# A change to a kernel

A Trainium2 kernel in raw Bass. Each change is traced through the code before it is run; then its result is given, and at the end why.

## The inputs

From the reference program:

~~~python
D_MODEL = 1024
BATCH = 1
SEQ = 256
DEPTH = 2
HGRN_HEADS = 4
HGRN_DIM = 128
HGRN_WIDTH = HGRN_HEADS * HGRN_DIM
RET_HEADS = 4
RET_DIM = 128
RET_WIDTH = RET_HEADS * RET_DIM
SWA_Q_HEADS = 8
SWA_KV_HEADS = 2
SWA_DIM = 64
SWA_Q_WIDTH = SWA_Q_HEADS * SWA_DIM
SWA_KV_WIDTH = SWA_KV_HEADS * SWA_DIM
WINDOW = 128
SWA_BLOCK = 128
N_BRANCHES = 3
CHUNK = 64
ROPE_THETA = 10000.0
N_MEM = 256
X_HEADS = 4
X_DIM = D_MODEL // X_HEADS
PEER_HEADS = 8
PEER_N_KEYS = 128
PEER_N_EXPERTS = PEER_N_KEYS * PEER_N_KEYS
PEER_TOPK = 16
PEER_QDIM = 256
PEER_HALF = PEER_QDIM // 2
PEER_TOK_BLOCK = 128
EPS = 1e-6
NEG_BIG = -1e30
TINY = 1e-30
IN_SIZES = (HGRN_WIDTH,) * 4 + (RET_WIDTH,) * 4 + (SWA_Q_WIDTH, SWA_KV_WIDTH, SWA_KV_WIDTH, N_BRANCHES * D_MODEL)
IN_COLS = int(sum(IN_SIZES))
IN_SPLITS = tuple(int(c) for c in np.cumsum(IN_SIZES)[:-1])
kernel_name = 'hybrid_hgrn2_retnet_swa_peer'
_drawn_inputs = setup_inputs
def setup_inputs(seed: int = 0) -> dict:
    key = jax.random.key(seed)
    ks = jax.random.split(key, 24)
    f32 = jnp.float32
    nrm = lambda k, shape, scale: jax.random.normal(k, shape, f32) * scale
    gain = lambda k, shape: 1.0 + 0.02 * jax.random.normal(k, shape, f32)
    offset = jax.random.randint(ks[2], (BATCH, 1), 0, 4096, dtype=jnp.int32)
    positions = offset + jnp.arange(SEQ, dtype=jnp.int32)[None, :]
    return {
        'x': nrm(ks[0], (BATCH, SEQ, D_MODEL), 1.0),
        'mem': nrm(ks[1], (BATCH, N_MEM, D_MODEL), 1.0),
        'positions': positions,
        'ln_mix': gain(ks[3], (DEPTH, D_MODEL)),
        'w_in': nrm(ks[4], (DEPTH, D_MODEL, IN_COLS), D_MODEL ** -0.5),
        'lb_param': nrm(ks[5], (DEPTH, HGRN_WIDTH), 1.0),
        'hgrn_norm': gain(ks[6], (DEPTH, HGRN_WIDTH)),
        'swa_sinks': nrm(ks[7], (DEPTH, SWA_Q_HEADS), 0.5),
        'w_br_hgrn': nrm(ks[8], (DEPTH, HGRN_WIDTH, D_MODEL), HGRN_WIDTH ** -0.5),
        'w_br_ret': nrm(ks[9], (DEPTH, RET_WIDTH, D_MODEL), RET_WIDTH ** -0.5),
        'w_br_swa': nrm(ks[10], (DEPTH, SWA_Q_WIDTH, D_MODEL), SWA_Q_WIDTH ** -0.5),
        'w_out': nrm(ks[11], (DEPTH, D_MODEL, D_MODEL), D_MODEL ** -0.5),
        'ln_xq': gain(ks[12], (DEPTH, D_MODEL)),
        'ln_xkv': gain(ks[13], (DEPTH, D_MODEL)),
        'w_xq': nrm(ks[14], (DEPTH, D_MODEL, D_MODEL), D_MODEL ** -0.5),
        'w_xk': nrm(ks[15], (DEPTH, D_MODEL, D_MODEL), D_MODEL ** -0.5),
        'w_xv': nrm(ks[16], (DEPTH, D_MODEL, D_MODEL), D_MODEL ** -0.5),
        'w_xo': nrm(ks[17], (DEPTH, D_MODEL, D_MODEL), D_MODEL ** -0.5),
        'ln_ffn': gain(ks[18], (DEPTH, D_MODEL)),
        'peer_wq': nrm(ks[19], (DEPTH, D_MODEL, PEER_HEADS * PEER_QDIM), D_MODEL ** -0.5),
        'peer_keys': nrm(ks[20], (DEPTH, 2, PEER_HEADS, PEER_N_KEYS, PEER_HALF), PEER_HALF ** -0.5),
        'peer_u': nrm(ks[21], (DEPTH, PEER_N_EXPERTS, D_MODEL), D_MODEL ** -0.5),
        'peer_v': nrm(ks[22], (DEPTH, PEER_N_EXPERTS, D_MODEL), PEER_HEADS ** -0.5),
        'ln_final': gain(ks[23], (D_MODEL,)),
    }
def setup_inputs(seed=0):
    import zlib
    import numpy as np
    out = dict(_drawn_inputs(seed))
    spreads = {}
    factors = {'swa_sinks': 4.165, 'ln_xq': 3.651, 'ln_xkv': 3.042, 'ln_final': 2.904}
    for name, (base, spread) in spreads.items():
        noise = np.random.default_rng([zlib.crc32(name.encode()), seed]).standard_normal(out[name].shape)
        drawn = base * np.exp(spread * noise) if base else spread * noise
        out[name] = jnp.asarray(drawn.astype(out[name].dtype))
    for name, factor in factors.items():
        out[name] = (out[name] * factor).astype(out[name].dtype)
    return out
~~~

## The kernel

This version passes the check below. Parts that the changes do not touch are left out, as marked.

~~~python
from contextlib import ExitStack
import numpy as np
import concourse.bass as bass
from concourse import mybir
ALU = mybir.AluOpType
ACT = mybir.ActivationFunctionType
AX = mybir.AxisListType
F32 = mybir.dt.float32
F32R = mybir.dt.float32r
BF16 = mybir.dt.bfloat16
I32 = mybir.dt.int32
U32 = mybir.dt.uint32
P = 128
D = 1024
KC = D // P
T = 256
NT = T // P
DEPTH = 2
EPS = 1e-6
TINY = 1e-30
NEG_BIG = -1e30
HEADS = 4
# ... lines 23 to 27 left out
NK = 128
SLOTS = 4
AHEAD = 96
BATCH = 4
CHUNK = 16
CHUNKS = T // CHUNK
# ... lines 34 to 44 left out
G_BR0, G_LATE, G_BR1, G_BR2 = 15, 16, 17, 18
G_BR = (G_BR0, G_BR1, G_BR2)
# ... lines 47 to 51 left out
G_TAIL = G_MAIN + N_MAIN
N_TAIL = AHEAD // SLOTS
GROUPS = G_TAIL + N_TAIL
T_RQ, T_RV, T_RG, T_SQ, T_SKV, T_HF, T_HQ, T_HI, T_HG, T_GATE = 0, 8, 10, 14, 18, 20, 24, 28, 30, 34
T_LATE = 58
T_BR = (54, 62, 66)
# ... lines 58 to 60 left out
GATES_OF = (0, KC, 2 * KC)
HALF = 64
LEVELS = (0, 1, 2, 4, 8, 16, 32, 64, 128)
def lay_constants():
# ... lines 65 to 70 left out
    def rotation(dim):
        r = np.zeros((P, P), f)
        for p in range(P):
            half = (p % dim) < dim // 2
# ... lines 75 to 99 left out
def build(nc, a):
    ctx = ExitStack()
    with ctx:
# ... lines 103 to 105 left out
        def sem(name):
            if name not in sems:
                sems[name] = ctx.enter_context(nc.semaphore(name))
            return sems[name]
        x = sb("x", [P, KC, T])
        ring = sb("ring", [P, SLOTS, D])
        w_hi = sb("w_hi", [P, SLOTS, D], F32R)
        w_lo = sb("w_lo", [P, SLOTS, D], F32R)
        h_r = sb("h_r", [P, 2, KC, T], F32R)
        with nc.sbuf_tensor("o_r", [P, 6144], F32R) as o_r:
# ... lines 116 to 118 left out
        ident = sb("ident", [P, P])
# ... lines 120 to 122 left out
        zeros = sb("zeros", [P, P], BF16)
# ... lines 124 to 131 left out
        eps_pair = sb("eps", [P, 2])
        eps, spare = eps_pair[:, 0:1], eps_pair[:, 1:2]
# ... lines 134 to 136 left out
        mx = sb("mx", [P, 8])
        rsum = sb("rsum", [P, 8])
# ... lines 139 to 165 left out
        gates = part(14592, 24, T)
# ... lines 167 to 191 left out
        square = part(14592, KC, T)
# ... lines 193 to 226 left out
        branch_r = [part(0, 3, HEADS, T, of=o_r), part(3072, 3, HEADS, T, of=o_r)]
# ... lines 228 to 232 left out
        hr = [h_r[:, 0], h_r[:, 1]]
        gated_r = [part(0, 2, T, of=o_r), part(512, 2, T, of=o_r)]
        bank = ctx.enter_context(nc.psum_tensor("banks", [P, 8, 512], F32))
# ... lines 236 to 245 left out
        top_p = bank[:, 3, 3 * P + TOPK:3 * P + 2 * TOPK]
        def pair_of(b):
            return bank[:, b, :].rearrange("p (c t) -> p c t", c=2)
# ... lines 249 to 254 stand in the diff
            return bank[:, 4 + n % 2, 0:T]
        def late_scores(i):
            return bank[:, 2 + i % 2, 0:256].rearrange("p (j b m) -> p j b m", j=HEADS * NT, m=LEVELS[i])
        def row_sum(t):
            return bank[:, 2 * t:2 * t + 2, :].rearrange("p b n -> p (b n)")
        def wide_out(n):
            return bank[:, 4 + n % 2, :].rearrange("p (u t) -> p u t", u=2)
        def table_out(parity):
            return pview(6 - 4 * parity, 2, "p (t u b) -> p t u b", t=BATCH, u=2)
# ... lines 264 to 266 left out
        def bc(ap, axis, n):
            s = list(ap.shape)
            s.insert(axis, n)
            return ap.unsqueeze(axis).to_broadcast(s)
        def loaded(eng, g, s):
            eng.wait_ge(sem(f"slot{s}_loaded"), (g + 1) * 16)
        def used(eng, g, s):
            eng.wait_ge(sem(f"slot{s}_used"), g + 2)
        block = ctx.enter_context(nc.Block())
        @block.sync
        def _(sp):
            sp.dma_start(lbp, a["lb"]).then_inc(sem("lb_loaded"), 16)
            sp.dma_start(smalls[:, :, :], a["small"]).then_inc(sem("small_loaded"), 16)
            def load(g, s):
                sp.dma_start(ring[:, s, :], a["stream"][bass.ds(g * SLOTS + s, 1)].rearrange("a p n -> (a p) n")
                             ).then_inc(sem(f"slot{s}_loaded"), 16)
# ... lines 283 to 293 left out
            for l in range(DEPTH):
                def gate_tile(j, parity):
                    sp.wait_ge(sem("multiplied"), l * NK + j * GB - GB)
                    sp.dma_start(gate_tiles[:, parity], a["gates"][:, :, bass.ds(j * GB, GB), :].rearrange("c p b t -> p c b t")
                                 ).then_inc(sem(f"gate{parity}_loaded"), 16)
# ... lines 299 to 303 left out
                for parity in range(2):
                    sp.wait_ge(sem(f"gates_kept{parity}"), l * 128 + 144)
                sp.dma_start(gate_tiles[:, 0], a["gates"][:, :, 0:GB, :].rearrange("c p b t -> p c b t")
                             ).then_inc(sem("gate0_loaded"), 16)
                refills(G_MAIN + 1)
                sp.dma_start(gate_tiles[:, 1], a["gates"][:, :, GB:2 * GB, :].rearrange("c p b t -> p c b t")
                             ).then_inc(sem("gate1_loaded"), 16)
# ... lines 311 to 354 left out
        def _(pe):
# ... lines 356 to 359 left out
            for s in range(SLOTS):
                pe.sem_inc(sem(f"slot{s}_used"), 1)
# ... lines 362 to 378 left out
            def folded_sum(n):
                pe.wait_ge(sem("tiles_folded"), n + 1)
                pe.matmul(bank[:, 6, 0:T], ones[:, :], square[:, 0, :], start=True, stop=True).then_inc(sem("summed"), 1)
            for l in range(DEPTH):
                def ev(name, n=1, per=1):
                    pe.wait_ge(sem(name), l * per + n)
                def settle():
                    pe.sem_inc(sem("pe_settled"), 1)
                def wait_tile(g, s):
                    pe.wait_ge(sem(f"low{s}"), l * GROUPS + g + 1)
                def bank_free(n):
                    pe.wait_ge(sem("bank_free"), l * TILES + n + 1)
                def all_free(n):
                    pe.wait_ge(sem("bank_free"), l * TILES + n + 2)
                def product3(out, lhs, rhs, first, last):
                    pe.matmul(out, lhs[0], rhs[0], start=first, stop=False)
                    pe.matmul(out, lhs[0], rhs[1], start=False, stop=False)
                    return pe.matmul(out, lhs[1], rhs[0], start=False, stop=last)
                def weights(s, k):
                    return [w[:, s, k * P:(k + 1) * P] for w in (w_hi, w_lo)]
                def feature_tile(g, s, n, src, norm=None, pairs=None, parts=None):
                    wait_tile(g, s)
                    bank_free(n)
                    for k in range(KC):
                        if norm is not None:
                            ev("p_ready", norm * SLOTS + k // 2 + 1, 3 * SLOTS)
                        if parts:
                            ev(parts, k + 1, KC)
                        if pairs and k % 2 == 0:
                            ev(pairs, k // 2 + 1, KC // 2)
                        m = product3(tile_out(s), weights(s, k), [v[:, k, :] for v in src], k == 0, k == KC - 1)
                    m.then_inc(sem(f"slot{s}_used"), 1)
                def wide_tile(g, s, n, src, pairs=None):
# ... lines 412 to 419 stand in the diff
                    m.then_inc(sem(f"slot{s}_used"), 1)
                def token_group(g, n, src):
                    for s in range(SLOTS):
                        wait_tile(g, s)
                        for t in range(NT):
                            if s == 0:
                                bank_free(n + t)
                            for c in range(2):
                                k = 2 * s + c
                                m = product3(bank[:, 4 + t, :], [v[:, k, t * P:(t + 1) * P] for v in src],
                                             [w[:, s, c * 512:(c + 1) * 512] for w in (w_hi, w_lo)], k == 0, k == KC - 1)
                            if t:
                                m.then_inc(sem(f"slot{s}_used"), 1)
# ... lines 433 to 465 left out
                for s in range(2, SLOTS):
                    wait_tile(G_SKV, s)
                    pe.sem_inc(sem(f"slot{s}_used"), 1)
# ... lines 469 to 528 left out
                if l == 0:
                    rms_sums(square, KC, sem("mem_squared"), 1, bank[:, 6, 0:T]).then_inc(sem("mem_summed"), 1)
# ... lines 531 to 577 left out
                for q in range(12):
                    feature_tile(G_GATE + 2 + q // SLOTS, q % SLOTS, T_GATE + 8 + q, hr)
                    if q % 3:
                        i = q // 3 * 2 + q % 3
                        if i < 7:
                            level(i)
                        elif i == 7:
                            level_halves()
# ... lines 586 to 600 stand in the diff
                ev("cross_out")
                weighted(hi, recurrent, 6).then_inc(sem("hgrn_summed"), 1)
                all_free(T_LATE)
                group(G_LATE, T_LATE, feature_tile, hr)
# ... lines 605 to 609 left out
                with pe.Fori(0, 2) as i:
                    for s in range(SLOTS):
                        wide_tile(G_OUT + i, s, T_OUT + i * SLOTS + s, h_r, pairs=None if s else "mixed_low")
# ... lines 613 to 651 left out
                def key_scores(i, r):
                    pe.wait_ge(sem("bank_free"), l * TILES + T_WQ + (i * 2 + r + 1) * SLOTS + 2)
# ... lines 654 to 676 left out
                def up(g, s, b, parity):
                    wait_tile(g, s)
                    pe.wait_ge(sem("up_free"), l * NK + b + 1)
                    for k in range(KC):
                        m = product3(tile_out(parity), weights(s, k), [v[:, k, :] for v in hr], k == 0, k == KC - 1)
                    m.then_inc(sem(f"slot{s}_used"), 1)
                def up_wide(g, s, b, parity):
                    wait_tile(g, s)
                    pe.wait_ge(sem("up_free"), l * NK + b + 1)
# ... lines 686 to 689 left out
                    m.then_inc(sem(f"slot{s}_used"), 1)
# ... lines 691 to 717 left out
                        up(G_AHEAD + PURE + (q + 2) // SLOTS + i * (WOVEN // SLOTS), (q + 2) % SLOTS,
                           ALONE + q + i * WOVEN, q)
                for q in range(ALONE + MIXED * WOVEN, AHEAD):
# ... lines 721 to 736 stand in the diff
                                m = pe.matmul(bank[:, 2 * t + half, :], gated_r[v][:, parity, t * P:(t + 1) * P],
# ... lines 738 to 752 stand in the diff
                        for k in range(KC):
                            if k % 4 == 0:
                                ev(f"y_out{t}{k // 4}")
                            m = pe.transpose(bank[:, 4 + k // 2, (k % 2) * T + t * P:(k % 2) * T + (t + 1) * P],
                                             y_rows[:, t, k * P:(k + 1) * P], ident[:, :])
# ... lines 758 to 760 left out
        def _(act):
            def high_part(g, s):
                loaded(act, g, s)
                act.activation(w_hi[:, s, :], ring[:, s, :], ACT.Copy).then_inc(sem(f"high{s}"), 1)
            act.sem_inc(sem("bank_free"), 2)
# ... lines 766 to 769 left out
            for parity in range(2):
                act.sem_inc(sem(f"gates_kept{parity}"), 16)
# ... lines 772 to 777 left out
            def unscaled_high(b, gain):
                for k in (2 * b, 2 * b + 1):
                    act.activation(u_r[0][:, k, :], x[:, k, :], ACT.Copy, scale=gain[:, k:k + 1]).then_inc(sem("u_high"), 1)
# ... lines 781 to 794 left out
            for l in range(DEPTH):
                def ev(name, n=1, per=1):
                    act.wait_ge(sem(name), l * per + n)
                def copied(n):
                    act.wait_ge(sem("bank_free"), l * TILES + n + 2)
                def split_next(g, s):
                    used(act, l * GROUPS + g, s)
                    high_part(l * GROUPS + g + 1, s)
                def parts(src, dst, made, at, per, done):
                    ev(made, at, per)
                    act.activation(dst, src, ACT.Copy).then_inc(sem(done), 1)
# ... lines 806 to 819 left out
                def evac(g, s, dst):
                    used(act, l * GROUPS + g, s)
                    act.activation(dst, tile_out(s).rearrange("p (a t) -> p a t", a=dst.shape[1]), ACT.Copy
                                   ).then_inc(sem("bank_free"), 1)
# ... lines 824 to 839 left out
                def token_half(t, g, n, dst):
# ... lines 841 to 844 left out
                    act.activation(dst(t), bank[:, 4 + t, :], ACT.Copy).then_inc(sem("bank_free"), 1)
# ... lines 846 to 869 left out
                act.activation(rtmp, ro, ACT.Square).then_inc(sem("ret_squared"), 1)
# ... lines 871 to 874 left out
                act.activation(rrms, pview(0, 2, "p (h t) -> p h t", h=HEADS), ACT.Sqrt, bias=eps[:, :],
                               scale=1.0 / P).then_inc(sem("ret_rooted"), 1)
                evac_group(G_HQ, by_feature(hq))
                def window_exp(half, heads=range(4)):
                    ev("win_max", half + 1, 2)
                    for j in heads:
                        for t, (c0, c1) in enumerate(((0, P), (P, 3 * P))):
                            c = j * 2 + t
                            act.activation(wp[:, j, c0:c1], wp[:, j, c0:c1], ACT.Exp, bias=negm[:, c:c + 1],
                                           accum_out=rsum[:, c:c + 1]).then_inc(sem("win_exp"), 1)
# ... lines 885 to 894 left out
                if l == 0:
                    act.wait_ge(sem("mem_loaded"), 16)
                    act.activation(square, mem, ACT.Square).then_inc(sem("mem_squared"), 1)
# ... lines 898 to 947 left out
                gates_on(GATES_OF[0], KC).then_inc(sem("gates_ready"), 1)
                scores_across()
                gates_on(GATES_OF[1], KC).then_inc(sem("gates_ready"), 1)
# ... lines 951 to 957 left out
                act.activation(span.rearrange("p (h t) -> p h t", h=HEADS), ro, ACT.Square
                               ).then_inc(sem("hgrn_squared"), 1)
                for s in range(SLOTS):
                    evac(G_LATE, s, gates[:, GATES_OF[2] + SLOTS + s:GATES_OF[2] + SLOTS + s + 1, :])
                copied(T_LATE + SLOTS)
                gates_on(GATES_OF[2] + SLOTS, SLOTS).then_inc(sem("gates_ready"), 1)
                ev("hgrn_normsum")
                act.activation(rinv[:, :], bank[:, 2, 0:T], ACT.Sqrt, bias=eps[:, :], scale=1.0 / 512
                               ).then_inc(sem("hgrn_rooted"), 1)
                split_next(G_BR1, 0)
# ... lines 968 to 977 stand in the diff
                for k in range(KC):
                    if k < SLOTS:
                        for c in (2 * k, 2 * k + 1):
                            parts(mem[:, c, :], mn_r[0][:, c, :], "mn_made", c + 1, KC, "mn_high")
                    split_next(G_OUT + k // SLOTS, k % SLOTS)
# ... lines 983 to 1002 left out
                for c in range(8):
                    if c == 4:
                        split_next(G_XV, 0)
                    act.activation(xp[:, c, :], xs[:, c, :], ACT.Exp, bias=negm[:, c:c + 1],
                                   scale=(2 * P) ** -0.5, accum_out=rsum[:, c:c + 1]).then_inc(sem("x_exp"), 1)
# ... lines 1008 to 1019 left out
                for i in range(2):
                    for s in range(SLOTS):
                        split_next(G_XO + i, s)
                        k = i * SLOTS + s
                        act.wait_ge(sem("bank_free"), l * TILES + T_XO + k + 3)
# ... lines 1025 to 1047 left out
                def gelu(g, s, parity, slot):
                    used(act, l * GROUPS + g, s)
                    act.activation(actv[:, slot, :] if isinstance(slot, int) else
                                   actv[:, bass.ds(slot, 1), :].rearrange("p a t -> p (a t)"),
                                   tile_out(parity), ACT.Gelu).then_inc(sem("up_free"), 1)
# ... lines 1053 to 1093 left out
                def gated_high(m, parity):
                    act.wait_ge(sem("multiplied"), l * NK + m + 1)
# ... lines 1096 to 1101 left out
                def gelu_whole(n, r):
                    act.wait_ge(sem("up_whole"), l * (NK - AHEAD) + n + 1)
# ... lines 1104 to 1106 left out
                def main(i, first):
                    for r in range(2):
# ... lines 1109 to 1112 left out
                        split_next(G_MAIN + i, 2 * r + 1)
                gated_high(0, 0)
                main(0, True)
                with act.Fori(1, N_MAIN) as i:
                    main(i, False)
# ... lines 1118 to 1123 stand in the diff
                            split_next(G_TAIL + i, s)
# ... lines 1125 to 1157 stand in the diff
                        unscaled_high(b, small)
                    if b:
                        squares(b - 1)
                squares(KC // 2 - 1)
        @block.vector
        def _(dve):
            chained = [0]
            def link(ins):
                chained[0] += 1
                ins.then_inc(sem("setup_chain"), 1)
                dve.wait_ge(sem("setup_chain"), chained[0])
# ... lines 1169 to 1191 left out
            def low_whole(g, s):
                dve.wait_ge(sem(f"high{s}"), g + 1)
                dve.tensor_tensor(w_lo[:, s, :], ring[:, s, :], w_hi[:, s, :], ALU.subtract).then_inc(sem(f"low{s}"), 1)
# ... lines 1195 to 1205 left out
            def fold_pair(l, b):
# ... lines 1207 to 1210 left out
                dve.tensor_tensor(o, o, square[:, 2 * b:2 * b + 2, :], ALU.add).then_inc(sem("folded"), 1)
# ... lines 1212 to 1219 left out
            for l in range(DEPTH):
                def link(ins):
                    chained[0] += 1
                    ins.then_inc(sem("chain"), 1)
                    dve.wait_ge(sem("chain"), chained[0])
                def ev(name, n=1, per=1):
                    dve.wait_ge(sem(name), l * per + n)
                def settle():
                    dve.sem_inc(sem("settled"), 1)
                def out_of_banks(n):
                    dve.wait_ge(sem("bank_free"), l * TILES + n + 2)
                def low_of(dst, src, hi, high, at, per, done):
                    ev(high, at, per)
                    dve.tensor_tensor(dst, src, hi, ALU.subtract).then_inc(sem(done), 1)
# ... lines 1234 to 1252 left out
                def scaled_evac(g, s, dst):
                    used(dve, l * GROUPS + g, s)
                    dve.tensor_tensor(dst, tile_out(s), rinv[:, :], ALU.mult).then_inc(sem("bank_free"), 1)
                def first_evac(t):
                    scaled_evac(G_RQ + t // SLOTS, t % SLOTS, part(0, 2 * HEADS, T)[:, t, :])
                def scaled_pair(b, gain):
                    for c in range(2):
                        k = 2 * b + c
                        ins = dve.scalar_tensor_tensor(pair_of(b)[:, c, :], x[:, k, :], gain[:, k:k + 1], rinv_p,
                                                       ALU.mult, ALU.mult)
                    ins.then_inc(sem("p_made"), 1)
# ... lines 1264 to 1323 left out
                def window_softmax(half, between=None):
# ... lines 1325 to 1332 left out
                    dve.tensor_scalar(negm[:, :], mx[:, :], -1.0, None, ALU.mult).then_inc(sem("win_max"), 1)
# ... lines 1334 to 1365 left out
                def take_level(i):
                    ev("level_scored", i + 1, 9)
                    if i == 0:
                        dve.memset(st_own[HALF:P, :, 0:HALF], 0.0)
                        own = bank[:, 0, :].rearrange("p (j t) -> p j t", j=HEADS * NT)
                        for p0 in (0, HALF):
                            rows = slice(p0, p0 + HALF)
                            ins = dve.tensor_tensor(st_own[rows, :, rows], own[rows], bc(ident[rows, rows], 1, HEADS * NT), ALU.mult)
                        return ins
                    settle()
                    if i == 7:
                        crossed = bank[:, 3, 0:4 * HALF].rearrange("p (j t) -> p j t", j=HEADS)
                        for n in range(2):
                            ins = dve.tensor_copy(st_own[0:HALF, n::2, HALF:P], crossed[n * HALF:(n + 1) * HALF])
                        return ins
                    m = LEVELS[i]
                    for p0 in (0, HALF):
# ... lines 1383 to 1385 left out
                        ins = dve.copy_predicated(late, mask, late_scores(i)[rows])
# ... lines 1387 to 1397 left out
                for i, m in enumerate(LEVELS):
# ... lines 1399 to 1407 left out
                    if i < 8:
                        c = halves(cum, m)
                        link(dve.tensor_tensor(c[:, :, 1, :], c[:, :, 1, :], bc(c[:, :, 0, m - 1], 2, m), ALU.add))
                        span_of(2 * m)
                    if i > 1:
                        link(take_level(i - 1))
# ... lines 1414 to 1420 stand in the diff
                    for s in tiles:
                        used(dve, l * GROUPS + G_BR[b], s)
                        y = bank[:, 4 + s % 2, :].rearrange("p (j t) -> p j t", j=2)
                        g = gates[:, g0 + 2 * s:g0 + 2 * s + 2, :]
                        o = mixed[s]
                        if b == 0:
                            dve.tensor_tensor(o, y, g, ALU.mult).then_inc(sem("bank_free"), 1)
                        else:
# ... lines 1429 to 1435 stand in the diff
                gate_branch(0)
                ev("hgrn_sig", 4, 4)
                link(dve.tensor_tensor(hgs, hgs, hg, ALU.mult))
                for hd in range(HEADS):
                    ins = dve.tensor_scalar(hgs[:, hd, :], hgs[:, hd, :], hgain[:, hd:hd + 1], None, ALU.mult)
                link(ins)
                ev("hgrn_squared")
                summed = pview(6, 2, "p (h t) -> p h t", h=HEADS)
                link(dve.tensor_tensor(summed, summed, hgs, ALU.mult))
                ev("mem_loaded", 16, 16)
# ... lines 1446 to 1459 stand in the diff
                    if k > 1:
                        dve.wait_ge(sem("tile_added"), (l * 2 + n) * (KC - 2) + k - 1)
                    dve.tensor_tensor(fold if k < KC - 1 else square[:, 0, :], fold, square[:, k, :], ALU.add
                                      ).then_inc(sem("tile_added" if k < KC - 1 else "tiles_folded"), 1)
                settle()
                def add_wide(g, k):
                    used(dve, l * GROUPS + g + k // SLOTS, k % SLOTS)
                    o = x[:, k, :]
                    link(dve.tensor_tensor(o, o, wide_out(k)[:, 1], ALU.add))
                    dve.tensor_tensor(o, o, tile_out(k), ALU.add).then_inc(sem("bank_free"), 1)
# ... lines 1470 to 1477 left out
                def add_low(n, dst):
                    ev("low_out", n + 1, 2 * KC)
                    k = n % KC
                    dve.tensor_tensor(dst[:, k, :], tile_out(k), dst[:, k, :], ALU.add).then_inc(sem("bank_free"), 1)
# ... lines 1482 to 1502 left out
                dve.tensor_scalar(negm[:, :], mx[:, :], -(2 * P) ** -0.5, None, ALU.mult).then_inc(sem("x_max"), 1)
                ev("x_exp", 8, 8)
                link(dve.reciprocal(rsum[:, :], rsum[:, :]))
                dve.tensor_tensor(xp, xp, bc(rsum[:, :], 2, N_MEM), ALU.mult).then_inc(sem("x_probs"), 1)
# ... lines 1507 to 1561 left out
                for t in range(NT):
                    dve.tensor_copy(idx_p, idx[:, t])
                    link(dve.tensor_copy(best_p, best[:, t]))
                    for c0, i0, i1, j1 in ((0, 0, HEAD, TOPK), (HEAD * TOPK, HEAD, TOPK, HEAD)):
                        ins = dve.tensor_tensor(
# ... lines 1567 to 1587 left out
                    for side in range(2):
# ... lines 1589 to 1592 left out
                        if t == NT - 1:
# ... lines 1594 to 1597 left out
                            dve.tensor_tensor(sel[:, side, 2, :].rearrange("p (h k) -> p h k", h=PH), cbest[:, side],
                                              bc(top_p[:, side * PH:(side + 1) * PH], 2, TOPK), ALU.mult).then_inc(sem("selected"), 1)
                def one_hots(i, j, parity):
# ... lines 1601 to 1604 left out
                    for t in range(BATCH):
                        at = bass.ds(i * P + j * BATCH + t, 1)
                        ins = dve.scalar_tensor_tensor(one2[:, parity, t], bc(iota_f[:, :], 1, 2), col2[:, at],
# ... lines 1608 to 1610 left out
                    ins.then_inc(sem("hot_ready"), 1)
                per_chunk = CHUNK // BATCH
                def spread_out(i, j, parity):
# ... lines 1614 to 1617 left out
                    dve.tensor_tensor(chunk, chunk, table[:, 1], ALU.add).then_inc(sem("spread_free"), 1)
                def low_part(g, s):
                    dve.wait_ge(sem(f"high{s}"), l * GROUPS + g + 1)
# ... lines 1621 to 1638 left out
                def multiply(m, slot, parity, b):
                    a3 = actv[:, slot, :] if isinstance(slot, int) else \
                        actv[:, bass.ds(slot, 1), :].rearrange("p a t -> p (a t)")
                    if not (isinstance(m, int) and m == 0):
                        dve.wait_ge(sem("gated"), l * NK + m)
# ... lines 1644 to 1646 left out
                def gated_low(m, parity):
                    dve.wait_ge(sem("gated_high"), l * NK + m + 1)
# ... lines 1649 to 1653 left out
                dve.wait_ge(sem("up_free"), l * NK + AHEAD + 2)
# ... lines 1655 to 1657 left out
                def add_up(n, r):
                    dve.wait_ge(sem("up_low"), l * (NK - AHEAD) + n + 1)
                    dve.tensor_tensor(tile_out(r), tile_out(r), low_half[:, r, :], ALU.add).then_inc(sem("up_whole"), 1)
# ... lines 1661 to 1676 left out
                def tail(i, last):
                    for r in range(16):
                        s, g = r % 4, G_TAIL + i * 4 + r // 4
                        n = NK - AHEAD + i * 16 + r
                        if not (last and r == 15):
                            used(dve, l * GROUPS + g - (s == 0), (s - 1) % 4)
                            dve.wait_ge(sem("up_free"), l * NK + n + 4)
# ... lines 1684 to 1689 left out
                        elif not (last and r > 12):
                            low_part(g + 1, s - 1)
                with dve.Fori(0, N_TAIL // 4 - 1) as i:
                    tail(i, False)
                tail(N_TAIL // 4 - 1, True)
# ... lines 1695 to 1700 stand in the diff
                            cols = slice(half * 512, half * 512 + 512)
                            dve.scalar_tensor_tensor(y_rows[:, t, cols], bank[:, 2 * t + half, :], mx[:, t:t + 1], gfin[:, cols],
# ... lines 1703 to 1712 stand in the diff
                    o = x[:, 2 * b:2 * b + 2, :]
                    dve.tensor_tensor(o, o, bank[:, 4 + b, :].rearrange("p (c t) -> p c t", c=2), ALU.add
                                      ).then_inc(sem("x_added"), 1)
                add_y(0)
                for b in range(KC // 2):
                    if b + 1 < KC // 2:
                        add_y(b + 1)
                    for k in (2 * b, 2 * b + 1):
                        if l + 1 < DEPTH:
                            unscaled_low(k, small, l * KC + KC)
                    if b == KC // 2 - 2 and l + 1 < DEPTH:
# ... lines 1724 to 1729 stand in the diff
    from concourse.bass_utils import run_bass_kernel_spmd
    f = np.float32
    def by_chunk(v):
# ... lines 1733 to 1737 left out
    def token_tiles(w):
        return w.reshape(SLOTS, 2, P, -1, 512).transpose(3, 0, 2, 1, 4).reshape(-1, P, D)
# ... lines 1740 to 1784 left out
    aps = {n: nc.dram_tensor(f"in_{n}", v.shape, mybir.dt.from_np(v.dtype), kind="ExternalInput").ap()
           for n, v in arrays.items()}
    aps["gates"] = nc.dram_tensor("gates_dram", (CHUNKS, P, NK, CHUNK), F32, kind="Internal").ap()
    aps["out"] = nc.dram_tensor("out_dram", (NT, P, D), F32, kind="ExternalOutput").ap()
# ... lines 1789 to 1792 left out
~~~

## The check

Each version is built for the chip and then run in the instruction-level simulator with its race detector on. The run must end, and the outputs must be finite and agree with the reference within bounds. A version can fail by a data race, a semaphore race, a deadlock, NaN or inf, wrong values, a read of memory that it has not written, or a refusal by the build. The simulator fills memory that was never written with NaN and refuses most reads of bytes that still belong to an earlier tile. The race detector takes semaphore waits and drains, with what follows from them, as order. Queue order serves between TensorE's matmuls and transposes, except in the row-tile case below; on another engine it does not order a compute instruction's write after an earlier compute instruction's read, whatever the distance. It also counts as data races, when nothing orders them, two engines on one PSUM bank and 32-partition quadrant, reads included; two matmuls from different row tiles of one tiling mode into one bank and quadrant; and two Pool instructions in which different Q7 cores both read or both write the same 16 partitions, the cores being counted from each operand's start partition. A wait on an engine's compute instruction covers its earlier compute instructions. Most reads of SBUF or PSUM bytes last written under another tensor's name are refused, padding included.

## Change 1, to the kernel above

~~~diff
--- before.py
+++ after.py
@@ -249,6 +249,7 @@
         mixed_2 = part(1024, 2, T)
         mixed = [mixed_2 if s == 2 else bank[:, s, :].rearrange("p (c t) -> p c t", c=2) for s in range(SLOTS)]
         mixed_end = [bank[:, 7 if s == 2 else s, :].rearrange("p (c t) -> p c t", c=2) for s in range(SLOTS)]
+        last_half = bank[:, 6, 0:T]
         def pview(b, banks, pattern, **k):
             return bank[:, b:b + banks, :].rearrange("p b n -> p (b n)").rearrange(pattern, **k)
         def tile_out(n):
@@ -412,8 +413,8 @@
                     wait_tile(g, s)
                     bank_free(n)
                     for k in range(KC):
-                        if pairs and k % 2 == 0:
-                            ev(pairs, k // 2 + 1, KC // 2)
+                        if pairs and (k % 2 == 0 or k == KC - 1):
+                            ev(pairs, k // 2 + 1 + (k == KC - 1), SLOTS + 1)
                         hi, lo = weights(s, k)
                         pe.matmul(wide_out(s), hi, src[:, :, k, :], start=(k == 0), stop=False)
                         m = pe.matmul(tile_out(s), lo, src[:, 0, k, :], start=False, stop=(k == KC - 1))
@@ -586,15 +587,18 @@
                         else:
                             level_across()
                 def branch_group(b):
-                    all_free(T_BR[b])
+                    if b < 2:
+                        all_free(T_BR[b])
                     ev("branch_low", (1, 3, 4)[b], 4)
                     for s in range(SLOTS):
                         wait_tile(G_BR[b], s)
                         bank_free(T_BR[b] + s)
                         for j in range(2):
+                            out = last_half if (b, s, j) == (2, SLOTS - 1, 1) else bank[:, 4 + s % 2, j * T:(j + 1) * T]
                             for k in range(4):
-                                m = product3(bank[:, 4 + s % 2, j * T:(j + 1) * T], weights(s, j * 4 + k),
-                                             [v[:, b, k, :] for v in branch_r], k == 0, k == 3)
+                                m = product3(out, weights(s, j * 4 + k), [v[:, b, k, :] for v in branch_r], k == 0, k == 3)
+                            if (b, s, j) == (2, SLOTS - 1, 0):
+                                m.then_inc(sem("mixed_half"), 1)
                         m.then_inc(sem(f"slot{s}_used"), 1)
                 branch_group(0)
                 ev("hgrn_scores")
@@ -721,16 +725,19 @@
                     up(G_AHEAD + q // SLOTS, q % SLOTS, q, q)
                 ev("sel_turned_out", 2, 2)
                 ev("spread_free", BATCHES + 2, BATCHES)
-                for b in range(4):
-                    pe.matmul(bank[:, b, :], zeros[:, :], bc(zeros[:, :], 1, 4), start=True, stop=True)
-                if l + 1 == DEPTH:
-                    for t in range(NT):
-                        for k in range(KC):
-                            pe.matmul(bank[:, 2 * t + k // 4, k % 4 * P:(k % 4 + 1) * P], x[:, k, t * P:(t + 1) * P],
-                                      ident[:, :], start=False, stop=True, skip_group_check=True)
-                def down(g, s, n, parity):
+                if l + 1 < DEPTH:
+                    for b in range(4):
+                        pe.matmul(bank[:, b, :], zeros[:, :], bc(zeros[:, :], 1, 4), start=True, stop=True)
+                else:
+                    for b in range(4):
+                        for q in range(4):
+                            pe.matmul(bank[:, b, q * P:(q + 1) * P], x[:, b % 2 * 4 + q, b // 2 * P:(b // 2 + 1) * P],
+                                      ident[:, :], start=(q == 0), stop=True, is_transpose=True, skip_group_check=True)
+                def down_ready(g, s, n):
                     wait_tile(g, s)
                     pe.wait_ge(sem("gated"), l * NK + n + 1)
+                def down(g, s, n, parity):
+                    down_ready(g, s, n)
                     for t in range(NT):
                         for u, v in ((0, 0), (1, 0), (0, 1)):
                             for half in range(2):
@@ -738,15 +745,35 @@
                                               (w_hi, w_lo)[u][:, s, half * 512:(half + 1) * 512],
                                               start=False, stop=True, skip_group_check=True)
                         m.then_inc(sem(f"slot{s}_used") if t else sem("down_half"), 1)
+                def down_part(s, parity, t, half):
+                    for u, v in ((0, 0), (1, 0), (0, 1)):
+                        m = pe.matmul(bank[:, 2 * t + half, :], gated_r[v][:, parity, t * P:(t + 1) * P],
+                                      (w_hi, w_lo)[u][:, s, half * 512:(half + 1) * 512],
+                                      start=False, stop=True, skip_group_check=True)
+                    return m
+                def last_downs(g, s, n):
+                    down_ready(g, s, n)
+                    down_part(s, 0, 0, 0)
+                    down_part(s, 0, 0, 1).then_inc(sem("down_half"), 1)
+                    down_part(s, 0, 1, 0)
+                    down_ready(g, s + 1, n + 1)
+                    down_part(s + 1, 1, 0, 0)
+                    down_part(s + 1, 1, 0, 1).then_inc(sem("down_half"), 1)
+                    down_part(s, 0, 1, 1).then_inc(sem(f"slot{s}_used"), 1)
+                    down_part(s + 1, 1, 1, 0).then_inc(sem("down_three"), 1)
+                    down_part(s + 1, 1, 1, 1).then_inc(sem(f"slot{s + 1}_used"), 1)
                 settle()
                 with pe.Fori(0, N_MAIN) as i:
                     for r in range(2):
                         up_wide(G_MAIN + i, 2 * r, AHEAD + i * 2 + r, r)
                         down(G_MAIN + i, 2 * r + 1, i * 2 + r, r)
                 settle()
-                with pe.Fori(0, N_TAIL) as i:
+                with pe.Fori(0, N_TAIL - 1) as i:
                     for s in range(SLOTS):
                         down(G_TAIL + i, s, NK - AHEAD + i * SLOTS + s, s % 2)
+                for s in range(2):
+                    down(GROUPS - 1, s, NK - SLOTS + s, s % 2)
+                last_downs(GROUPS - 1, 2, NK - 2)
                 if l + 1 < DEPTH:
                     pe.wait_ge(sem("up_free"), l * NK + NK + 2)
                     for t in range(NT):
@@ -968,10 +995,16 @@
                 parts(hgo, branch_r[0][:, 2, :, :], "hgrn_out", 1, 1, "branch_high")
                 for s in range(1, SLOTS):
                     split_next(G_BR1, s)
-                for s in range(SLOTS):
+                for s in range(SLOTS - 1):
                     split_next(G_BR2, s)
                     parts(mixed_end[s], hr[0][:, 2 * s:2 * s + 2, :], "mixed_ready", SLOTS + s + 1,
-                          2 * SLOTS, "mixed_high")
+                          2 * SLOTS + 1, "mixed_high")
+                def last_mixed_high(c):
+                    parts(mixed_end[SLOTS - 1][:, c, :], hr[0][:, KC - 2 + c, :], "mixed_ready", 2 * SLOTS + c,
+                          2 * SLOTS + 1, "mixed_high")
+                last_mixed_high(0)
+                split_next(G_BR2, SLOTS - 1)
+                last_mixed_high(1)
                 def square_of(k, n):
                     act.wait_ge(sem("bank_free"), l * TILES + n + k + 3)
                     act.activation(square[:, k, :] if k else fold, x[:, k, :], ACT.Square).then_inc(sem("squared"), 1)
@@ -1118,6 +1151,8 @@
                 gelu_whole(NK - AHEAD - 1, 1)
                 def tail(i, last):
                     for s in range(SLOTS):
+                        if last and s == 2 and l + 1 < DEPTH:
+                            split_next(GROUPS - 1, 0)
                         if not (last and s == SLOTS - 1):
                             gated_high(NK - AHEAD + i * SLOTS + s + 1, (s + 1) % 2)
                         if not last:
@@ -1125,33 +1160,38 @@
                 with act.Fori(0, N_TAIL - 1) as i:
                     tail(i, False)
                 tail(N_TAIL - 1, True)
+                act.activation(spare[:, :], eps[:, :], ACT.Sqrt)
                 if l + 1 < DEPTH:
-                    split_next(GROUPS - 1, 0)
                     split_next(GROUPS - 1, 1)
-                act.activation(spare[:, :], eps[:, :], ACT.Sqrt)
                 def y_out(t, half):
                     act.activation(y_rows[:, t, half * 512:(half + 1) * 512], bank[:, 2 * t + half, :], ACT.Copy
                                    ).then_inc(sem(f"y_out{t}{half}"), 1)
                 if l + 1 == DEPTH:
-                    for t in range(NT):
-                        if t == 0:
-                            ev("down_half", NK, NK)
-                        else:
-                            for s in range(SLOTS):
-                                used(act, l * GROUPS + GROUPS - 1, s)
-                        act.activation(square[:, 4 * t:4 * t + 4, :].rearrange("p k t -> p (k t)"), row_sum(t), ACT.Square,
-                                       accum_out=rsum[:, t:t + 1]).then_inc(sem("row_squared"), 1)
-                        act.wait_ge(sem("row_squared"), t + 1)
-                        act.activation(mx[:, t:t + 1], rsum[:, t:t + 1], ACT.Sqrt, bias=eps[:, :], scale=1.0 / D
-                                       ).then_inc(sem("row_rooted"), 1)
+                    ev("down_half", NK, NK)
+                    act.activation(square[:, 0:4, :].rearrange("p k t -> p (k t)"), row_sum(0), ACT.Square,
+                                   accum_out=rsum[:, 0:1]).then_inc(sem("row_squared"), 1)
+                    act.wait_ge(sem("row_squared"), 1)
+                    act.activation(mx[:, 0:1], rsum[:, 0:1], ACT.Sqrt, bias=eps[:, :], scale=1.0 / D
+                                   ).then_inc(sem("row_rooted"), 1)
+                    ev("down_three")
+                    act.activation(square[:, 4:6, :].rearrange("p k t -> p (k t)"), bank[:, 2, :], ACT.Square,
+                                   accum_out=rsum[:, 1:2]).then_inc(sem("row_squared"), 1)
+                    for s in range(SLOTS):
+                        used(act, l * GROUPS + GROUPS - 1, s)
+                    act.activation(square[:, 6:8, :].rearrange("p k t -> p (k t)"), bank[:, 3, :], ACT.Square,
+                                   accum_out=rsum[:, 2:3]).then_inc(sem("row_squared"), 1)
+                    act.wait_ge(sem("row_squared"), 3)
+                    act.wait_ge(sem("row_begun"), 1)
+                    act.activation(mx[:, 1:2], rsum[:, 2:3], ACT.Sqrt, bias=mx[:, 2:3], scale=1.0 / D
+                                   ).then_inc(sem("row_rooted"), 1)
                     continue
-                split_next(GROUPS - 1, 2)
                 ev("down_half", NK, NK)
                 y_out(0, 0)
                 y_out(0, 1)
                 for s in range(SLOTS):
                     used(act, l * GROUPS + GROUPS - 1, s)
                 y_out(1, 1)
+                split_next(GROUPS - 1, 2)
                 for b in range(KC // 2):
                     ev("x_added", b + 1, 4)
                     if l + 1 < DEPTH:
@@ -1414,7 +1454,30 @@
                 dve.sem_inc(sem("hgrn_scores"), 1)
                 def low_mixed(s):
                     low_of(hr[1][:, 2 * s:2 * s + 2, :], mixed_end[s], hr[0][:, 2 * s:2 * s + 2, :],
-                           "mixed_high", s + 1, SLOTS, "mixed_low")
+                           "mixed_high", s + 1, SLOTS + 1, "mixed_low")
+                def last_mixed():
+                    s = SLOTS - 1
+                    ys = bank[:, 4 + s % 2, 0:T], last_half
+                    for c in range(2):
+                        if c:
+                            used(dve, l * GROUPS + G_BR[2], s)
+                        else:
+                            ev("mixed_half")
+                        g = gates[:, GATES_OF[2] + 2 * s + c, :]
+                        ins = dve.tensor_tensor(g, ys[c], g, ALU.mult)
+                        if c:
+                            ins.then_inc(sem("bank_free"), 1)
+                            out_of_banks(T_BR[2] + s + 1)
+                        else:
+                            link(ins)
+                        dve.wait_ge(sem("mixed_ready"), l * (2 * SLOTS + 1) + s + 1)
+                        o = mixed_end[s][:, c, :]
+                        dve.tensor_tensor(o, o, g, ALU.add).then_inc(sem("mixed_ready"), 1)
+                        if not c:
+                            low_mixed(s - 1)
+                    for c in range(2):
+                        k = KC - 2 + c
+                        low_of(hr[1][:, k, :], mixed_end[s][:, c, :], hr[0][:, k, :], "mixed_high", SLOTS + c, SLOTS + 1, "mixed_low")
                 def gate_branch(b, tiles=range(SLOTS)):
                     g0 = GATES_OF[b]
                     ev("gates_ready", b + 1, 3)
@@ -1429,7 +1492,7 @@
                             dve.tensor_tensor(g, y, g, ALU.mult).then_inc(sem("bank_free"), 1)
                             out_of_banks(T_BR[b] + s + 1)
                             if b == 2:
-                                dve.wait_ge(sem("mixed_ready"), l * 2 * SLOTS + s + 1)
+                                dve.wait_ge(sem("mixed_ready"), l * (2 * SLOTS + 1) + s + 1)
                             dve.tensor_tensor(mixed_end[s], mixed_end[s] if b == 2 else o, g, ALU.add).then_inc(sem("mixed_ready"), 1)
                             if b == 2 and s:
                                 low_mixed(s - 1)
@@ -1446,14 +1509,15 @@
                 for k in range(KC):
                     dve.scalar_tensor_tensor(mem[:, k, :], mem[:, k, :], gain["xkv"][:, k:k + 1], minv[:, :],
                                              ALU.mult, ALU.mult).then_inc(sem("mn_made"), 1)
+                gate_branch(1, (0,))
                 ev("hgrn_rooted")
                 link(dve.reciprocal(rinv[:, :], rinv[:, :]))
                 dve.tensor_tensor(hgo, summed, bc(rinv[:, :], 1, HEADS), ALU.mult).then_inc(sem("hgrn_out"), 1)
-                gate_branch(1, (0,))
+                gate_branch(1, (1,))
                 low_of(branch_r[1][:, 2, :, :], hgo, branch_r[0][:, 2, :, :], "branch_high", 4, 4, "branch_low")
-                gate_branch(1, (1, 2, 3))
-                gate_branch(2)
-                low_mixed(SLOTS - 1)
+                gate_branch(1, (2, 3))
+                gate_branch(2, range(SLOTS - 1))
+                last_mixed()
                 settle()
                 def fold_tile(n, k):
                     dve.wait_ge(sem("squared"), l * SQUARES + KC // 2 + n * KC + k + 1)
@@ -1695,6 +1759,9 @@
                 if l + 1 == DEPTH:
                     dve.wait_ge(sem("gfin_loaded"), 16)
                     for t in range(NT):
+                        if t:
+                            dve.wait_ge(sem("row_squared"), 2)
+                            dve.tensor_scalar(mx[:, 2:3], rsum[:, 1:2], 1.0 / D, EPS, ALU.mult, ALU.add).then_inc(sem("row_begun"), 1)
                         dve.wait_ge(sem("row_rooted"), t + 1)
                         link(dve.reciprocal(mx[:, t:t + 1], mx[:, t:t + 1]))
                         for half in range(2):
@@ -1703,10 +1770,9 @@
                                                      ALU.mult, ALU.mult).then_inc(sem("final"), 1)
                     continue
                 link(dve.tensor_copy(small[:, :], smalls[:, l + 1, :]))
-                for s in range(SLOTS - 1):
+                for s in range(2):
                     low_whole(l * GROUPS + GROUPS, s)
-                for s in range(SLOTS):
-                    used(dve, l * GROUPS + GROUPS - 1, s)
+                ev("down_three")
                 dve.tensor_copy(y_rows[:, 1, 0:512], bank[:, 2, :]).then_inc(sem("y_out10"), 1)
                 def add_y(b):
                     ev("y_turned", b + 1, 4)
@@ -1724,6 +1790,7 @@
                         fold_pair(l + 1, 1)
                 if l + 1 < DEPTH:
                     fold_pair(l + 1, 2)
+                    low_whole(l * GROUPS + GROUPS, 2)
 def kernel(x, mem, positions, ln_mix, w_in, lb_param, hgrn_norm, swa_sinks, w_br_hgrn, w_br_ret, w_br_swa, w_out,
            ln_xq, ln_xkv, w_xq, w_xk, w_xv, w_xo, ln_ffn, peer_wq, peer_keys, peer_u, peer_v, ln_final):
     import concourse.bacc as bacc
~~~

### Trace

1. The hunks in order.
 - `last_half` names bank 6, columns 0:256.
 - `wide_tile` gains a wait at k == 7, with period 5.
 - `branch_group` drops `all_free` for b = 2, sends (2, 3, 1) to bank 6 and increments `mixed_half`.
 - The last layer seeds banks 0-3 with transposes of x in place of zeros plus adding matmuls.
 - `down_ready`, `down_part` and `last_downs` are new; they use `down_half`, `down_three` and slots 2 and 3.
 - ACT splits the last mixed tile in halves: `mixed_ready` 8 and 9, `mixed_high` 4 and 5.
 - The ACT tail moves `split_next` calls and cuts the row sums into three squares.
 - DVE gains `last_mixed`, reorders `gate_branch(1, ...)`, adds `row_begun`, waits `down_three`, and moves `low_whole(.., 2)`.

2. Does bank 6 still hold live data when PE writes `last_half`? `summed` is banks 6-7, and `hgo` is computed from it on DVE. The low part of `hgo` waits for `branch_high` 4, which follows `hgrn_out`, and is the fourth `branch_low`. `branch_group(2)` waits `branch_low` 4, so DVE has finished with `summed`. ACT squared it before `hgrn_squared`, which DVE waited on. The later writer of bank 6, `folded_sum`, waits on `tiles_folded`, which DVE raises after its bank 6 read. Bank 6 closes.

3. Does dropping `all_free(66)` let PE overwrite a tile? The base count is 2, so tile n evacuated means n + 3. `bank_free(66)` waits 67, tile 64 evacuated, the previous user of bank 4. s = 1 waits 68, tile 65, bank 5. s = 3 waits 70, tile 67, bank 5. Tile 69 is counted once, on c == 1, after the c == 0 read of bank 5 on the same engine. `wide_tile` for tile 71 waits 72, which is tile 69. These counts agree.

4. Is bank 5 read while PE writes it? `mixed_half` rides on the last j = 0 matmul, and j = 1 goes to bank 6. DVE reads bank 5 while PE writes bank 6: different banks. `ev("mixed_half")` waits l + 1, with one increment per layer.

5. The counters of the mixed tile. `mixed_ready` per layer: 4 from b = 1, 3 from b = 2, 2 from `last_mixed`, total 9. ACT waits 5, 6, 7, then 8 and 9, period 9. `mixed_high`: 3 + 2 = 5. DVE waits 1, 2, 3, then 4 and 5, period 5. `mixed_low`: also 5. PE at k = 0, 2, 4, 6 waits 1, 2, 3, 4 and at k = 7 waits 7 // 2 + 1 + 1 = 5. For l = 1 the offsets are 9, 5 and 5. All match.

6. Who touches the bank of `mixed_end[3]`? The list has `7 if s == 2 else s`, so s = 3 is bank 3, and the halves are columns 0:256 and 256:512 of the same 2 KiB bank. In DVE order `last_mixed` does:
 - c = 0: waits `mixed_half`, multiplies from bank 5, then `dve.tensor_tensor(o, o, g, ALU.add)` on bank 3 columns 0:256, `mixed_ready` = 8;
 - `low_mixed(2)`: waits `mixed_high` 3, reads bank 7;
 - c = 1: waits `used(.., G_BR[2], 3)`, reads bank 6, increments and waits `bank_free`, waits `mixed_ready` 4, then adds on bank 3 columns 256:512, reading and writing;
 - only afterwards the low parts, waiting `mixed_high` 4 and 5.
 ACT order: the third `mixed_high`, `last_mixed_high(0)` waiting `mixed_ready` 8 and reading bank 3 columns 0:256 (this gives `mixed_high` 4), `split_next(G_BR2, 3)`, `last_mixed_high(1)`.

7. Question: does anything order ACT's read of bank 3 (first half) before DVE's c = 1 add to bank 3? Each wait in between is tested for l = 0.
 - `mixed_high` 3 is raised by the tile in bank 7, which ACT does before `last_mixed_high(0)`; it covers earlier ACT work only.
 - `slot3_used` comes from PE's j = 1 matmul; PE's waits in that tile (`low3`, `bank_free`, `branch_low`) all precede `mixed_half` and so precede `mixed_ready` 8. PE never learns of ACT's read.
 - `bank_free` 72 is raised by DVE's own multiply.
 - `mixed_ready` >= 4 is long passed.
 The reverse order does not exist either: ACT starts at `mixed_ready` 8, which DVE raises before the c = 1 add. The two accesses are unordered on the same bank and all four quadrants. The columns differ, yet the Trainium skill's PSUM page states that collisions go by bank and quadrant, not by address, disjoint columns and ScalarE read against VectorE write included.

8. Was this hidden in the earlier form? The old loop added the whole of bank 3 once and ACT read it once after `mixed_ready` 8; neighbouring tiles lay in banks 0, 1, 7 and 3. ACT's read of tile s never met a DVE add to the same bank. The half split creates the pair. After the c = 1 add, DVE's low 0 waits `mixed_high` 4 but then reads bank 3 while ACT may be reading the second half for `mixed_high` 5: a second unordered pair on bank 3, read against read.

9. The seeding by transposes. For b = 0..3: chunk `b % 2 * 4 + q`, token block `b // 2`, the same layout as `bank 2t + k // 4`. `start=(q == 0)` clears the bank's bits once, later quarters find them clear and are set by an fp32 transpose, so `start=False` downs accumulate on x. Values stay sound.

10. The last downs. `gated` waits 127 and 128 for parities 0 and 1. `down_half` gets 126 + 2 = 128 = NK. `down_three` follows the last bank 2 write, both tiles included, while PE continues in bank 3 only; ACT's square of bank 2 or DVE's copy of bank 2 meets no PE write there. PE's queue is in order, so the slot increments cover both tokens.

11. Row sums at the last layer: `row_squared` 1, 2, 3; DVE waits 2 and writes `mx[:, 2:3]` from `rsum[:, 1:2]`, and ACT waits `row_begun` 1 before using it as bias. ACT's square of bank 3 writes `rsum[:, 2:3]`, another column. sqrt(sum3 / D + sum2 / D + EPS) is the intended root. No cycle: DVE needs `row_squared` 2, which ACT raises without `row_begun`.

12. The moved `gate_branch(1, (0,))` needs `branch_low` 3 on PE, not the `hgo` part; some weight-split lines around it are left out, so they are not judged. The counted waits show no cycle.

13. Forecast: counts, banks 5 and 6, and the tail hold. Bank 3 in `last_mixed` carries an ACT read with no order against DVE's second add, in layer 0 already, before any tail code. The detector judges by waits and not by timing, so a data race should be reported there first.

Verdict before the run: it fails with a data race (chance of passing: 4 in 100).

### Result

The version failed with a data race.

~~~text
PsumBankConflict: PSUM bank conflict (core 0): DVE READ(banks) and the earlier Activation READ(banks) both use PSUM bank 3, partitions 0-31, and nothing orders them: the earlier instruction is Activation instruction #220 and engine DVE is only synchronized with Activation instructions through #219.
Prior Instruction I-12586 : ACT Activation wait:S[mixed_ready]>=8 out=[dt.float32r@h_r_set+1536:[[4096, 128], [1, 256]]] in=[dt.float32@banks_set+1536:[[4096, 128], [1, 256]], 0, 1, 0] func=ActivationFunctionType.Copy  update:S[mixed_high]++1
Current Instruction I-15504 : DVE TensorTensor wait:S[mixed_ready]>=4 out=[dt.float32@banks_set+1792:[[4096, 128], [1, 256]]] in=[dt.float32@banks_set+1792:[[4096, 128], [1, 256]], dt.float32@arena_set+20480:[[27392, 128], [1, 256]]] op=AluOpType.add  update:S[mixed_ready]++1
~~~

## Trying a fix

Step 7 found it: `mixed_end[3]` is bank 3, +1536 its first half read by ACT #220, +1792 the second half added by DVE, synchronized only through #219. Step 8's read pair needs mending too. DVE must take `mixed_high` 4 and finish the first low part before that add.

~~~diff
--- before.py
+++ after.py
@@ -1459,4 +1459,7 @@
                     s = SLOTS - 1
                     ys = bank[:, 4 + s % 2, 0:T], last_half
+                    def last_low(c):
+                        k = KC - 2 + c
+                        low_of(hr[1][:, k, :], mixed_end[s][:, c, :], hr[0][:, k, :], "mixed_high", SLOTS + c, SLOTS + 1, "mixed_low")
                     for c in range(2):
                         if c:
@@ -1469,4 +1472,5 @@
                             ins.then_inc(sem("bank_free"), 1)
                             out_of_banks(T_BR[2] + s + 1)
+                            last_low(0)
                         else:
                             link(ins)
@@ -1476,7 +1480,5 @@
                         if not c:
                             low_mixed(s - 1)
-                    for c in range(2):
-                        k = KC - 2 + c
-                        low_of(hr[1][:, k, :], mixed_end[s][:, c, :], hr[0][:, k, :], "mixed_high", SLOTS + c, SLOTS + 1, "mixed_low")
+                    last_low(1)
                 def gate_branch(b, tiles=range(SLOTS)):
                     g0 = GATES_OF[b]
~~~

The second add now follows ACT's first read through `mixed_high` 4, and ACT's second read follows the first low part through `mixed_ready` 9. The last low part waits for `mixed_high` 5. Totals stay 9, 5 and 5, and ACT's first read needs nothing from the second add, so no cycle arises. The main risk is a second fault in the tail, such as the transpose seeding, the split row sums or the removed DVE waits. Chance of passing: 80 in 100.

The patched version deadlocked.

~~~text
DeadlockException: Deadlock detected!
simulate(): machine quiescent with 25 timeline(s) still parked — deadlock:
  core 0 I-12806: parked on SemWait { wait: SyncWait { sync_type: semaphore, id: 129, ant_name: Some("slot0_used"), wait_mode: sem_ge_imm, wait_value: Some(29), wait_reg: None }, receive_overhead_ns: 4 }
  core 0 I-15650: parked on SemWait { wait: SyncWait { sync_type: semaphore, id: 129, ant_name: Some("slot0_used"), wait_mode: sem_ge_imm, wait_value: Some(29), wait_reg: None }, receive_overhead_ns: 7 }
  core 0 I-15652: parked on DeviceAcquire { device: Engine { engine: DVE, component: WAIT_STAGE }, role: OTHER, parts: DeviceParts { mask: 65535, mode: 0 } }
  core 0 I-15654: parked on DeviceAcquire { device: Engine { engine: DVE, component: WAIT_STAGE }, role: OTHER, parts: DeviceParts { mask: 65535, mode: 0 } }
[cut]
~~~

### A second try, on top of the first

The first fault is gone: the run passes the mixed tile and shows a deadlock that the race hid. Both visible waits want `slot0_used` at 29. `used` waits for g + 2, so in layer 0 the tensor engine never finished slot 0 of group 27. The message is cut before any wait of that engine. `G_BR2` is 18, and two groups each for the output product and the four cross-attention products would likely make 27 `G_XO`. Its call is left out. The change gave every `wide_tile` with `pairs` a fifth wait at k == 7 and period `SLOTS + 1`, but only `mixed_low` gained a fifth increment. Another semaphore, likely passed at `G_XO`, still gives `KC // 2` a layer. The fifth wait and its period must belong to `mixed_low` alone; mending `wide_tile` covers every caller.

~~~diff
--- before.py
+++ after.py
@@ -414,6 +414,7 @@
                     bank_free(n)
                     for k in range(KC):
-                        if pairs and (k % 2 == 0 or k == KC - 1):
-                            ev(pairs, k // 2 + 1 + (k == KC - 1), SLOTS + 1)
+                        split = pairs == "mixed_low"
+                        if pairs and (k % 2 == 0 or (split and k == KC - 1)):
+                            ev(pairs, k // 2 + 1 + (k == KC - 1), KC // 2 + split)
                         hi, lo = weights(s, k)
                         pe.matmul(wide_out(s), hi, src[:, :, k, :], start=(k == 0), stop=False)
~~~

For `mixed_low` the waits stay 1 to 5 with period 5. Any other name gets back the waits 1 to 4 with period 4 that passed before the change, so layer 1 counts right as well. No access loses an order, since the earlier kernel used these same waits. What remains is the unexercised tail: transposes as seeds, the interleaved last downs, and `row_begun`; a further fault could show there. Chance of passing: 83 in 100.

The patched version passed the check.

The pass confirms both repairs in the simulator; the patched version was not run on a chip. The patch cures both faults and keeps the split in halves. It gives up the overlap of VectorE's second add with ScalarE's read of the first half, and of the first low part with ScalarE's read of the second half. That another `pairs` caller exists, and that it is `G_XO`, was a guess at left-out lines. The deadlock and the pass bear out the former, but no run names that caller or the semaphore on which it hung.

## Why change 1 failed

The rule comes from the race message and the Trainium skill's PSUM page: two engines on one bank and quadrant must be ordered, disjoint columns and reads included. Before the change DVE added each mixed tile whole and ACT read it once afterwards, and neighbouring tiles lay in different banks, so the count of `mixed_ready` was order enough between DVE's adds and ACT's reads.

The second fault has another rule: the period of a counted wait must equal what the semaphore named in the call gains per layer, and the count waited for within a layer must not exceed that gain plus the semaphore's base count. A helper that takes the name as an argument must keep both true for every caller. Before the change one count, `KC // 2`, suited every name passed as `pairs`.

By that page accesses that coincide on a chip raise `PSUM_COLLISION`, and the colliding reads mostly get wrong data; a write that collides only with a read, as DVE's would with ACT's read here, was measured to land intact. How often they coincide was not run.

The trace in hindsight. The forecast was right. Step 7 decided it: each DVE wait before the c = 1 add was tested, and none covers ACT's read. Step 8's second pair, low 0 against ACT's read of half 1, is real by the code, though no message names it; the patched version orders it by finishing low 0 before the second add.

Step 5's counts hold for the three semaphores that it names, but of the names passed as `pairs` it covers only `mixed_low`, the name in the one printed call with `pairs`. The wait for 5 at k == 7, with period 5, applied to every `pairs` name. With the race cured, the run deadlocked, and restricting both to `mixed_low` made it pass. Step 12's "The counted waits show no cycle" did not reach this: the hang came from a count that its semaphore does not attain within the layer. Step 13's forecast that the counts hold was therefore false. The pass supports steps 2, 3, 9, 10 and 11 in the simulator only, and no run tested those hunks alone.

To carry over. When a PSUM tile handed between two engines is split into column halves, check every access of one engine to one half against every access of the other engine to the other half, reads against reads included: each such pair must lie in different banks or quadrants, or be ordered by waits. When a shared helper's wait count changes, check it for every semaphore name passed to it.
